# A change to a kernel

A Trainium2 kernel in Tile for eight cores. Each change is traced through the code before it is run; then its result is given, and at the end why.

## The inputs

From the reference program:

~~~python
D_MODEL = 1024
BATCH = 1
SEQ = 512
DEPTH = 2
N_HEADS = 4
HEAD_DIM = D_MODEL // N_HEADS
BLOCK = 128
D_FF = 2816
N_EXPERTS = 8
TOP_K = 2
D_FF_EXPERT = D_FF // 4
PLE_DIM = 256
N_A = DEPTH // 2
N_B = DEPTH - N_A
N_DENSE = (DEPTH + 1) // 2
N_MOE = DEPTH // 2
DEEPNORM_ALPHA = (2.0 * DEPTH) ** 0.25
DEEPNORM_BETA = (8.0 * DEPTH) ** -0.25
FORGET_BIAS_INIT = 2.0
LN_EPS = 1e-5
kernel_name = "yoco_stickbreak_fox_moe_deepnorm"
_drawn_inputs = setup_float32
def setup_float32(seed: int = 0) -> dict:
    key = jax.random.key(0)
    ks = jax.random.split(key, 20)
    d = D_MODEL
    f32 = jnp.float32
    sd = d ** -0.5
    beta = DEEPNORM_BETA
    nrm = lambda k, shape: jax.random.normal(k, shape, f32)
    x = nrm(ks[0], (BATCH, SEQ, d))
    p = nrm(ks[1], (DEPTH, BATCH, SEQ, PLE_DIM))
    qkv_col_scale = jnp.concatenate([jnp.ones((2 * d,), f32), jnp.full((d,), beta, f32)])
    a_w_qkv = nrm(ks[2], (N_A, d, 3 * d)) * sd * qkv_col_scale
    a_w_o = nrm(ks[3], (N_A, d, d)) * sd * beta
    kvf_col_scale = jnp.concatenate([jnp.ones((d,), f32), jnp.full((d,), beta, f32),
                                     jnp.ones((N_HEADS,), f32)])
    kvf_w = nrm(ks[4], (d, 2 * d + N_HEADS)) * sd * kvf_col_scale
    kvf_b_f = FORGET_BIAS_INIT + 0.1 * nrm(ks[5], (N_HEADS,))
    b_w_q = nrm(ks[6], (N_B, d, d)) * sd
    b_w_o = nrm(ks[7], (N_B, d, d)) * sd * beta
    ffn_w_gu = nrm(ks[8], (N_DENSE, d, 2 * D_FF)) * sd
    ffn_w_down = nrm(ks[9], (N_DENSE, D_FF, d)) * (D_FF ** -0.5) * beta
    moe_w_router = nrm(ks[10], (N_MOE, d, N_EXPERTS)) * sd
    moe_w_gu = nrm(ks[11], (N_MOE, N_EXPERTS, d, 2 * D_FF_EXPERT)) * sd
    moe_w_down = nrm(ks[12], (N_MOE, N_EXPERTS, D_FF_EXPERT, d)) * (D_FF_EXPERT ** -0.5) * beta
    ple_w_proj = nrm(ks[13], (DEPTH, PLE_DIM, d)) * (PLE_DIM ** -0.5) * beta
    ple_w_gate = nrm(ks[14], (DEPTH, d, d)) * sd
    ln_g = 1.0 + 0.02 * nrm(ks[15], (DEPTH, 2, d))
    ln_b = 0.02 * nrm(ks[16], (DEPTH, 2, d))
    return {"x": x, "p": p, "a_w_qkv": a_w_qkv, "a_w_o": a_w_o,
            "kvf_w": kvf_w, "kvf_b_f": kvf_b_f, "b_w_q": b_w_q, "b_w_o": b_w_o,
            "ffn_w_gu": ffn_w_gu, "ffn_w_down": ffn_w_down,
            "moe_w_router": moe_w_router, "moe_w_gu": moe_w_gu, "moe_w_down": moe_w_down,
            "ple_w_proj": ple_w_proj, "ple_w_gate": ple_w_gate,
            "ln_g": ln_g, "ln_b": ln_b}
def setup_float32(seed=0):
    import zlib
    import numpy as np
    out = dict(_drawn_inputs(seed))
    spreads = {}
    factors = {'kvf_b_f': 64.0}
    for name, (base, spread) in spreads.items():
        noise = np.random.default_rng([zlib.crc32(name.encode()), seed]).standard_normal(out[name].shape)
        drawn = base * np.exp(spread * noise) if base else spread * noise
        out[name] = jnp.asarray(drawn.astype(out[name].dtype))
    for name, factor in factors.items():
        out[name] = (out[name] * factor).astype(out[name].dtype)
    return out
def setup_inputs():
    return {k: jnp.asarray(v).astype(jnp.bfloat16) for k, v in setup_float32(0).items()}
~~~

## The kernel

This version passes the check below.

~~~python
import numpy as np
import ml_dtypes
import concourse.bass as bass
from concourse import mybir
BF = mybir.dt.bfloat16
F32 = mybir.dt.float32
ACT = mybir.ActivationFunctionType
ALU = mybir.AluOpType
AX = mybir.AxisListType
PSUM = bass.MemoryType.PSUM
G8 = [list(range(8))]
ALPHA = float((2.0 * 2) ** 0.25)
EPS = 1e-5
SCALE = 1.0 / 16.0
NEG = -1.0e30
ALL8 = ("core_a", "core_b", "hbm")
def input_shard_spec():
    return {
        "p": (None, None, ALL8, None),
        "ffn_w_down": (None, ALL8, None),
        "moe_w_gu": (None, ALL8, None, None),
        "moe_w_down": (None, ALL8, None, None),
    }
def _static_consts():
    c = np.zeros((128, 128 * 6 + 64), np.float32)
    i = np.arange(128)
    c[:, 0:128] = np.eye(128)
    c[:, 128:256] = (i[:, None] > i[None, :])
    c[:, 256:384] = 1.0
    c[:, 384:512] = (i[:, None] <= i[None, :])
    c[:, 512:640] = 1.0
    c[:, 640:704] = np.arange(1, 65)[None, :]
    c[:, 704:832] = 1.0 / 1024.0
    return c.astype(ml_dtypes.bfloat16)
def _core_consts():
    out = np.zeros((8, 128, 64 + 256), np.float32)
    for core in range(8):
        p = core % 2
        q = np.arange(64)
        tok = 64 * (q // 32) + 32 * p + q % 32
        out[core, :, 0:64] = (np.arange(128)[:, None] < tok[None, :])
        q = np.arange(128)
        tok = 64 * (q // 32) + 32 * p + q % 32
        out[core, :, 64:320] = np.where(np.arange(256)[None, :] <= tok[:, None], 0.0, NEG)
    return out.reshape(8 * 128, -1).astype(ml_dtypes.bfloat16)
def kernel(tc, ins, outs):
    nc = tc.nc
    out = outs[0]
    x = ins["x"][0]
    V, S, P, T = nc.vector, nc.scalar, nc.gpsimd, nc.tensor
    c_static = nc.inline_tensor(_static_consts(), "c_static")
    c_core = nc.inline_tensor(_core_consts(), "c_core")
    pid_s = nc.sync.partition_id()
    pid_v = nc.vector.partition_id()
    h_s = pid_s // 2
    p_v = pid_v % 2
    ctx = []
    LNEXP = "natural_log_exp_and_others"
    def order(a, b, cls=mybir.DependencyClass.NoSync):
        tc.add_manual_dep(a.ins, b.ins.name, mybir.DependencyInfo(cls, mybir.DependencyReason.DATA), reason="order")
        return a
    def gate_on(dmas, b):
        for d in dmas:
            order(d, b, mybir.DependencyClass.Sync)
    def pool(name, bufs=1, **kw):
        cm = tc.tile_pool(name=name, bufs=bufs, **kw)
        ctx.append(cm)
        return cm.__enter__()
    const = pool("const")
    wts = pool("wts")
    act = pool("act")
    tmp = pool("tmp", bufs=2)
    ex = pool("ex")
    ps = pool("ps", bufs=6, space=PSUM)
    psz = pool("psz", bufs=2, space=PSUM)
    def bank(name="bank", dt=F32):
        n = 512 if dt == F32 else 1024
        return ps.tile([128, n], dt, name=name, tag="bank")
    sc = const.tile([128, 832], BF, name="sc")
    ident_t = const.tile([128, 128], BF, name="ident_t")
    nc.sync.dma_start(out=ident_t[:], in_=c_static[:, 0:128])
    ident = ident_t[:, :]
    tri_tail = sc[:, 128:256]
    ones = sc[:, 256:384]
    ones_avg = sc[:, 704:832]
    x_sb = act.tile([128, 4, 1024], BF, name="x_sb", tag="big8")
    for c in range(4):
        nc.sync.dma_start(out=x_sb[:, c, :], in_=x[c * 128:(c + 1) * 128, :])
    def load(name, shape, src, tag=None):
        t = wts.tile(shape, BF, name=name, tag=tag or name)
        nc.sync.dma_start(out=t[:], in_=src)
        return t
    wqkv = ins["a_w_qkv"][0].rearrange("(k q) n -> q k n", q=128)
    wa = [wts.tile([128, 8, 256], BF, name=f"wa{j}", tag=f"wqkv{j}") for j in range(3)]
    for j in (1, 0, 2):
        nc.sync.dma_start(out=wa[j][:], in_=wqkv[:, :, bass.ds(h_s * 256 + 1024 * j, 256)])
    nc.sync.dma_start(out=sc[:], in_=c_static[:, :])
    cc_t = const.tile([128, 320], BF, name="cc_t")
    nc.sync.dma_start(out=cc_t[:], in_=c_core[bass.ds(pid_s * 128, 128), :])
    maskA = cc_t[:, 0:64]
    maskB = cc_t[:, 64:320]
    lnp = const.tile([64, 128], BF, name="lnp")
    for j, nm in enumerate(("ln_g", "ln_b")):
        nc.sync.dma_start(out=lnp[j * 32:(j + 1) * 32, :], in_=ins[nm].rearrange("i j (k q) -> (i j k) q", q=128))
    p_sb = act.tile([64, 2, 256], BF, name="p_sb")
    nc.sync.dma_start(out=p_sb[:], in_=ins["p"][:, 0].rearrange("l t c -> t l c"))
    def dma(out_, in_):
        return nc.sync.dma_start(out=out_, in_=in_)
    def load8(t, src, n=2):
        v = src.rearrange("(k q) n -> q k n", q=128)
        w = 8 // n
        return [dma(t[:, i * w:(i + 1) * w], v[:, i * w:(i + 1) * w]) for i in range(n)]
    wo_a = wts.tile([128, 8, 1024], BF, name="wo_a", tag="wo")
    load8(wo_a, ins["a_w_o"][0])
    wgu = wts.tile([128, 2, 8, 352], BF, name="wgu")
    gsrc = ins["ffn_w_gu"][0].rearrange("(k q) n -> q k n", q=128)
    for j in range(2):
        dma(wgu[:, j], gsrc[:, :, bass.ds(pid_s * 352 + 2816 * j, 352)])
    wproj = {}
    def load_proj(i):
        wproj[i] = wts.tile([128, 2, 1024], BF, name=f"wproj{i}", tag="wproj")
        return [dma(wproj[i][:], ins["ple_w_proj"][i].rearrange("(k q) n -> q k n", q=128))]
    def exch(name, shape, dt=BF):
        return ex.tile(shape, dt, name=name)
    oA_r = exch("oA_r", [128, 8, 64])
    x1_r = [exch(f"x1_r{h}", [128, 8, 256 + 8 * h]) for h in range(2)]
    yA_r = [exch(f"yA_r{i}", [128, 8, 256]) for i in range(2)]
    x2_r = [exch(f"x2_r{h}", [128, 4, 512]) for h in range(2)]
    oB_r = exch("oB_r", [128, 8, 64])
    allbufs = [oA_r, *x1_r, *yA_r, *x2_r, oB_r]
    ccm = tc.collective(replica_groups=G8, shared_outs=[b[:] for b in allbufs], sems=19)
    cc = ccm.__enter__()
    semi = iter(cc.sems)
    def a2a(dst, src, pat="R p S f -> S p R f"):
        sm = next(semi)
        inc = cc.remote_dma_broadcast_einops(dst[:], src[:], remote_sem=sm, rearrange=pat)
        cc.wait_inc(sm, inc, acquire=[dst[:]])
    def allg(dst, src, pat="R p f -> S p R f"):
        sm = next(semi)
        inc = cc.remote_dma_broadcast_einops(dst[:], src[:], remote_sem=sm, repeat=pat)
        cc.wait_inc(sm, inc, acquire=[dst[:]])
    xT = act.tile([128, 8, 512], BF, name="xT", tag="xT")
    for c in range(4):
        b = bank("tp", BF)
        for k in range(8):
            T.transpose(b[:, k * 128:(k + 1) * 128], x_sb[:, c, k * 128:(k + 1) * 128], ident)
        V.tensor_copy(xT[:, 0:4, c * 128:(c + 1) * 128], b[:, 0:512].rearrange("q (k t) -> q k t", t=128))
        S.copy(xT[:, 4:8, c * 128:(c + 1) * 128], b[:, 512:1024].rearrange("q (k t) -> q k t", t=128))
    pid_t = nc.tensor.partition_id()
    p_t = pid_t % 2
    def own_q(xk):
        return xk.rearrange("q (m s) -> q m s", s=64)[:, :, bass.ds(p_t * 32, 32)]
    def ple_proj(l):
        b = bank("proj")
        for m in range(8):
            for k in range(2):
                T.matmul(b[:, m * 64:(m + 1) * 64], lhsT=wproj[l][:, k, m * 128:(m + 1) * 128], rhs=pT[:, l, k, :],
                         start=(k == 0), stop=(k == 1))
        t = act.tile([128, 512], F32, name=f"proj{l}")
        V.tensor_copy(t[:], b[:])
        return t
    OFF = [0, 256, 448, 576, 640]
    def proj_T(wt, rhs_of_k, n, dst, nm):
        for m in range(2):
            b = bank(nm)
            for k in range(8):
                T.matmul(b[:, 0:n], lhsT=wt[:, k, m * 128:(m + 1) * 128], rhs=rhs_of_k(k), start=(k == 0), stop=(k == 7))
            (V.tensor_copy if m == 0 else S.copy)(dst[:, m, :], b[:, 0:n])
    kT = act.tile([128, 2, 512], BF, name="kT", tag="kT")
    proj_T(wa[1], lambda k: xT[:, k, :], 512, kT, "kTp")
    qT = act.tile([128, 2, 256], BF, name="qT", tag="qT")
    proj_T(wa[0], lambda k: own_q(xT[:, k, :]), 256, qT, "qTp")
    spf = act.tile([128, 640], F32, name="spf")
    spb = act.tile([128, 640], BF, name="spb")
    ls = act.tile([128, 640], F32, name="ls")
    zb = [bank("z0"), bank("z1")]
    zslot = [zb[0][:, 0:256], zb[0][:, 256:448], zb[1][:, 0:128], zb[1][:, 128:192]]
    for kb in range(4):
        for m in range(2):
            T.matmul(zslot[kb], lhsT=kT[:, m, kb * 128:(kb + 1) * 128], rhs=qT[:, m, kb * 64:256], start=(m == 0), stop=(m == 1))
    S.preload_act_table(ACT.Softplus)
    for b, lo, hi in ((zb[0], 0, 448), (zb[1], 448, 640)):
        n = hi - lo
        last = S.activation(spf[:, lo:hi], b[:, 0:n], ACT.Softplus, scale=SCALE)
        V.scalar_tensor_tensor(ls[:, lo:hi], b[:, 0:n], SCALE, spf[:, lo:hi], op0=ALU.mult, op1=ALU.subtract)
        P.tensor_copy(spb[:, lo:hi], spf[:, lo:hi])
    order(S.preload_act_table_set(LNEXP), last)
    for kb in range(4):
        V.tensor_tensor(spb[:, OFF[kb]:OFF[kb] + 64], spf[:, OFF[kb]:OFF[kb] + 64], maskA, op=ALU.mult)
    v_sb = act.tile([128, 4, 256], BF, name="v_sb", tag="v_sb")
    for c in range(4):
        b = bank("vp")
        for k in range(8):
            T.matmul(b[:, 0:256], lhsT=xT[:, k, c * 128:(c + 1) * 128], rhs=wa[2][:, k, :], start=(k == 0), stop=(k == 7))
        (V.tensor_copy if c % 2 == 0 else S.copy)(v_sb[:, c, :], b[:, 0:256])
    tb = [bank("t0"), bank("t1")]
    tslot = [tb[0][:, 0:256], tb[0][:, 256:448], tb[1][:, 0:128], tb[1][:, 128:192]]
    for kb in range(4):
        T.matmul(tslot[kb], lhsT=tri_tail, rhs=spb[:, OFF[kb]:OFF[kb + 1]], start=True, stop=(kb == 3))
        for j in range(kb + 1, 4):
            n = 256 - 64 * j
            T.matmul(tslot[kb][:, (j - kb) * 64:(j - kb) * 64 + n], lhsT=ones, rhs=spb[:, OFF[j]:OFF[j + 1]],
                     start=False, stop=(j == 3))
    aT = act.tile([128, 640], BF, name="aT")
    for b, lo, hi in ((tb[0], 0, 448), (tb[1], 448, 640)):
        V.tensor_tensor(ls[:, lo:hi], ls[:, lo:hi], b[:, 0:hi - lo], op=ALU.subtract)
        S.activation(aT[:, lo:hi], ls[:, lo:hi], ACT.Exp)
    for kb in range(4):
        V.tensor_tensor(aT[:, OFF[kb]:OFF[kb] + 64], aT[:, OFF[kb]:OFF[kb] + 64], maskA, op=ALU.mult)
    def attn_out(lhs, rhs_of, dst, nm):
        osend = act.tile([128, 8, 64], BF, name=nm)
        for m in range(2):
            b = bank("o")
            for kb in range(4):
                T.matmul(b[:, kb * 64:256], lhsT=lhs[:, kb, m * 128:(m + 1) * 128], rhs=rhs_of(kb),
                         start=(kb == 0), stop=(kb == 3))
            (V.tensor_copy if m == 0 else S.copy)(osend[:, :, m * 32:(m + 1) * 32],
                                                  b[:, 0:256].rearrange("q (s t) -> q s t", t=32))
        a2a(dst, osend)
    x0 = act.tile([128, 512], F32, name="x0", tag="xf")
    V.tensor_copy(x0[:].rearrange("q (k t) -> q k t", t=64), xT[:, :, bass.ds(pid_v * 64, 64)])
    lng = const.tile([128, 2, 2, 2, 8], F32, name="lng")
    b = bank("tp", BF)
    T.transpose(b[:, 0:64], lnp[:], ident[0:64, 0:64])
    V.tensor_copy(lng[:].rearrange("q a i j k -> q (a i j k)"), b[:, 0:64])
    pT = act.tile([128, 2, 2, 64], BF, name="pT")
    b = bank("tp", BF)
    for l in range(2):
        for k in range(2):
            T.transpose(b[:, (l * 2 + k) * 64:(l * 2 + k + 1) * 64], p_sb[:, l, k * 128:(k + 1) * 128], ident[0:64, 0:64])
    V.tensor_copy(pT[:].rearrange("q l k t -> q (l k t)"), b[:, 0:256])
    attn_out(v_sb, lambda kb: aT[:, OFF[kb]:OFF[kb + 1]], oA_r, "oA_s")
    first_mm = [None]
    def hv(t, h):
        return t[:, h * 256:(h + 1) * 256].rearrange("q (k t) -> q k t", t=64)
    def zbanks(xf, nm):
        hi = act.tile([128, 512], BF, name=nm + "hi", tag="rhi")
        lo = act.tile([128, 512], BF, name=nm + "lo", tag="rlo")
        S.mul(hi[:], xf[:], ALPHA)
        V.scalar_tensor_tensor(lo[:], xf[:], ALPHA, hi[:], op0=ALU.mult, op1=ALU.subtract)
        bs = []
        for h in range(2):
            b = psz.tile([128, 512], F32, name="zz", tag="zz")
            T.matmul(b[:, 0:256], lhsT=ident, rhs=hi[:, h * 256:(h + 1) * 256], start=True, stop=False)
            T.matmul(b[:, 0:256], lhsT=ident, rhs=lo[:, h * 256:(h + 1) * 256], start=False, stop=False)
            bs.append(b)
        return bs
    def wo_mm(bs, wo, src):
        r = src[:].rearrange("q (h p) (m t) -> q h m p t", p=2, m=2)
        for n in range(8):
            for k in range(8):
                i = T.matmul(bs[n // 4][:, (n % 4) * 64:(n % 4 + 1) * 64], lhsT=wo[:, k, n * 128:(n + 1) * 128],
                             rhs=r[:, k // 2, k % 2], start=False, stop=(k == 7 and n % 4 == 3))
                if n == 0 and k == 0:
                    first_mm[0] = i
    def layer_norm(bs, i, j, nm, nxt, after=None):
        eng = (V, P)
        def par(a, h):
            return lng[:, a, i, j, 4 * h:4 * h + 4].unsqueeze(2).to_broadcast([128, 4, 64])
        def bc(t):
            return t.unsqueeze(1).to_broadcast([128, 4, 64])
        zs = act.tile([128, 2, 8, 64], BF, name="zs", tag="zs")
        zg = [act.tile([128, 4, 64], F32, name=f"zg{h}", tag=f"zg{h}") for h in range(2)]
        st = bank("st")
        for h in range(2):
            src = bs[h][:, 0:256].rearrange("q (k t) -> q k t", t=64)
            V.tensor_copy(zs[:, 0, 4 * h:4 * h + 4], src)
            S.activation(zs[:, 1, 4 * h:4 * h + 4], src, ACT.Square)
            V.tensor_tensor(zg[h][:], src, par(0, h), op=ALU.mult)
            for k in range(4 * h, 4 * h + 4):
                i_st = T.matmul(st[:, 0:128], lhsT=ones_avg, rhs=zs[:, :, k], start=(k == 0), stop=(k == 7))
                if k == 0 and after is not None:
                    order(i_st, after)
        mean = tmp.tile([128, 64], F32, name="mean", tag="mean")
        msq = tmp.tile([128, 64], F32, name="msq", tag="msq")
        rs = tmp.tile([128, 64], F32, name="rs", tag="rs")
        mg = [tmp.tile([128, 4, 64], F32, name=f"mg{h}", tag=f"mg{h}") for h in range(2)]
        S.activation(msq[:], st[:, 0:64], ACT.Square)
        V.tensor_copy(mean[:], st[:, 0:64])
        P.tensor_tensor(mg[1][:], bc(mean), par(0, 1), op=ALU.mult)
        V.tensor_tensor(rs[:], st[:, 64:128], msq[:], op=ALU.subtract)
        V.tensor_scalar(rs[:], rs[:], 0.0, EPS, op0=ALU.max, op1=ALU.add)
        S.activation(rs[:], rs[:], ACT.Ln)
        last = S.activation(rs[:], rs[:], ACT.Exp, scale=-0.5)
        order(S.preload_act_table(nxt), last)
        V.tensor_tensor(mg[0][:], bc(mean), par(0, 0), op=ALU.mult)
        xb = []
        for h in range(2):
            eng[h].tensor_tensor(zg[h][:], zg[h][:], mg[h][:], op=ALU.subtract)
            V.tensor_tensor(zg[h][:], zg[h][:], bc(rs), op=ALU.mult)
            t = act.tile([128, 256], BF, name=f"{nm}b{h}", tag=f"xb{h}")
            V.tensor_tensor(t[:].rearrange("q (k t) -> q k t", t=64), zg[h][:], par(1, h), op=ALU.add)
            xb.append(t)
        def full():
            xf = act.tile([128, 512], F32, name=nm + "f", tag="xf")
            for h in range(2):
                P.tensor_tensor(hv(xf, h), zg[h][:], par(1, h), op=ALU.add)
            return xf
        return xb, full
    zA = zbanks(x0, "x0")
    wo_mm(zA, wo_a, oA_r)
    wdn = wts.tile([128, 3, 1024], BF, name="wdn")
    dsrc = ins["ffn_w_down"][0]
    gate_on([*load_proj(0), dma(wdn[:, 0:2], dsrc[0:256].rearrange("(k q) n -> q k n", q=128)),
             dma(wdn[0:96, 2], dsrc[256:352])], first_mm[0])
    x1b, x1full = layer_norm(zA, 0, 0, "x1", ACT.Silu)
    for h in range(2):
        allg(x1_r[h][:, :, 0:256], x1b[h])
    zA = zbanks(x1full(), "x1")
    projA = ple_proj(0)
    def rview(t, k):
        return t[k // 4][:, :, (k % 4) * 64:(k % 4 + 1) * 64]
    def swiglu(gslice, uslice, ff, src, wd, dst, nm):
        nch = (ff + 127) // 128
        hT = act.tile([128, nch, 512], BF, name=nm + "h", tag="xT")
        for c in range(nch):
            w = min(128, ff - c * 128)
            bg, bu = bank("g"), bank("u")
            for k in range(8):
                mm = T.matmul(bg[0:w, :], lhsT=gslice(k, c * 128, w), rhs=rview(src, k), start=(k == 0), stop=(k == 7))
                if c == 0 and k == 0:
                    first_mm[0] = mm
            for k in range(8):
                T.matmul(bu[0:w, :], lhsT=uslice(k, c * 128, w), rhs=rview(src, k), start=(k == 0), stop=(k == 7))
            sg = tmp.tile([128, 512], BF, name="sg", tag="sg")
            last = S.activation(sg[0:w], bg[0:w, :], ACT.Silu)
            V.tensor_tensor(hT[0:w, c], bu[0:w, :], sg[0:w], op=ALU.mult)
        order(S.preload_act_table_set(LNEXP), last)
        for half in range(2):
            ys = tmp.tile([128, 8, 256], BF, name="ys", tag="ys")
            for m4 in range(4):
                m = half * 4 + m4
                b = bank("y")
                for c in range(nch):
                    w = min(128, ff - c * 128)
                    T.matmul(b[:, :], lhsT=wd[0:w, c, m * 128:(m + 1) * 128], rhs=hT[0:w, c], start=(c == 0), stop=(c == nch - 1))
                (V.tensor_copy if m % 2 == 0 else S.copy)(ys[:, :, m4 * 64:(m4 + 1) * 64],
                                                          b[:, :].rearrange("q (s t) -> q s t", t=64))
            a2a(dst[half], ys)
    first_rs, last_rs = [None], [None]
    def rsum(bs, src):
        for h in range(2):
            for r in range(8):
                i = T.matmul(bs[h][:, 0:256], lhsT=ident, rhs=src[h][:, r, :], start=False, stop=(r == 7))
                if h == 0 and r == 0:
                    first_rs[0] = i
        last_rs[0] = i
    swiglu(lambda k, c, w: wgu[:, 0, k, c:c + w], lambda k, c, w: wgu[:, 1, k, c:c + w], 352, x1_r, wdn, yA_r, "fA")
    kvs = ins["kvf_w"].rearrange("(k q) n -> q k n", q=128)
    wb = wts.tile([128, 8, 256], BF, name="wbk", tag="wqkv1")
    wbv = wts.tile([128, 8, 257], BF, name="wbv", tag="wqkv2")
    wbq = wts.tile([128, 8, 256], BF, name="wbq", tag="wqkv0")
    bf_bc = const.tile([128, 1], BF, name="bf_bc")
    wrt = const.tile([128, 8, 8], BF, name="wrt")
    wpg_a = wts.tile([128, 8, 1024], BF, name="wpg_a", tag="wpg")
    wmgu = wts.tile([128, 8, 1408], BF, name="wmgu")
    wmsrc = ins["moe_w_gu"][0, 0].rearrange("(k q) n -> q k n", q=128)
    with nc.allow_non_contiguous_dma(reason="forget column"):
        gate_on([*load8(wpg_a, ins["ple_w_gate"][0]),
                 dma(wbv[:, :, 0:256], kvs[:, :, bass.ds(h_s * 256 + 1024, 256)]),
                 dma(wbv[:, :, 256:257], kvs[:, :, bass.ds(h_s + 2048, 1)]),
                 dma(wb[:], kvs[:, :, bass.ds(h_s * 256, 256)]),
                 dma(wbq[:], ins["b_w_q"][0].rearrange("(k q) n -> q k n", q=128)[:, :, bass.ds(h_s * 256, 256)]),
                 dma(bf_bc[:], ins["kvf_b_f"][None, bass.ds(h_s, 1)].to_broadcast([128, 1])),
                 dma(wrt[:], ins["moe_w_router"][0].rearrange("(k q) n -> q k n", q=128))], first_mm[0])
    rsum(zA, yA_r)
    gate_on([dma(wmgu[:, 2 * i:2 * i + 2], wmsrc[:, 2 * i:2 * i + 2]) for i in range(4)], first_rs[0])
    y1b, y1full = layer_norm(zA, 0, 1, "y1", ACT.Sigmoid, after=last_rs[0])
    def ple(wg, yb, yfull, proj, nm, after):
        yf = yfull()
        xf = act.tile([128, 512], F32, name=nm + "f", tag="plef")
        for h in range(2):
            b = bank("pg")
            for n in range(4 * h, 4 * h + 4):
                for k in range(8):
                    T.matmul(b[:, (n % 4) * 64:(n % 4 + 1) * 64], lhsT=wg[:, k, n * 128:(n + 1) * 128],
                             rhs=yb[k // 4][:, (k % 4) * 64:(k % 4 + 1) * 64], start=(k == 0), stop=(k == 7))
            cs = slice(h * 256, (h + 1) * 256)
            sg = tmp.tile([128, 256], F32, name="psg", tag="psg")
            last = S.activation(sg[:], b[:, 0:256], ACT.Sigmoid)
            if h == 1:
                order(S.preload_act_table_set(LNEXP), last)
            V.tensor_tensor(sg[:], sg[:], proj[:, cs], op=ALU.mult)
            ob = act.tile([128, 256], BF, name=f"{nm}b{h}", tag=f"plb{h}")
            V.tensor_tensor(ob[:], sg[:], yf[:, cs], op=ALU.add)
            after(h, ob)
            P.tensor_tensor(xf[:, cs], sg[:], yf[:, cs], op=ALU.add)
        return xf
    x2f = ple(wpg_a, y1b, y1full, projA, "x2",
              lambda h, ob: allg(x2_r[h], ob[:].rearrange("q (k t) -> q k t", t=64), "R p k t -> S p k (R t)"))
    zB = zbanks(x2f, "x2")
    def x2k(k):
        return x2_r[k // 4][:, k % 4, :]
    v2 = act.tile([128, 4, 256], BF, name="v2", tag="v_sb")
    ft = act.tile([128, 4], F32, name="ft")
    for c in range(4):
        b = bank("vp")
        for k in range(8):
            mm = T.matmul(b[:, 0:257], lhsT=x2k(k)[:, c * 128:(c + 1) * 128], rhs=wbv[:, k, :],
                     start=(k == 0), stop=(k == 7))
            if c == 0 and k == 0:
                first_mm[0] = mm
        if c == 0:
            wo_b = wts.tile([128, 8, 1024], BF, name="wo_b", tag="wo")
            wpg_b = wts.tile([128, 8, 1024], BF, name="wpg_b", tag="wpg")
            wmdn = wts.tile([128, 6, 1024], BF, name="wmdn")
            msrc = ins["moe_w_down"][0, 0]
            gate_on([*load8(wo_b, ins["b_w_o"][0]),
                     dma(wmdn[:, 0:5], msrc[0:640].rearrange("(k q) n -> q k n", q=128)),
                     dma(wmdn[0:64, 5], msrc[640:704]), *load_proj(1),
                     *load8(wpg_b, ins["ple_w_gate"][1])], first_mm[0])
        V.tensor_copy(ft[:, c:c + 1], b[:, 256:257])
        (V.tensor_copy if c % 2 == 0 else S.copy)(v2[:, c, :], b[:, 0:256])
    bff = const.tile([128, 1], F32, name="bff")
    V.tensor_copy(bff[:], bf_bc[:])
    V.tensor_scalar(ft[:], ft[:], bff[:, 0:1], None, op0=ALU.add)
    fa = act.tile([128, 4], F32, name="fa")
    S.activation(fa[:], ft[:], ACT.Abs)
    S.activation(fa[:], fa[:], ACT.Exp, scale=-1.0)
    S.activation(fa[:], fa[:], ACT.Ln, bias=1.0)
    fm = act.tile([128, 4], F32, name="fm")
    V.tensor_scalar(fm[:], ft[:], -1.0, 0.0, op0=ALU.mult, op1=ALU.max)
    V.tensor_tensor(fm[:], fm[:], fa[:], op=ALU.add)
    V.tensor_scalar(fm[:], fm[:], 16.0, None, op0=ALU.mult)
    lhi = act.tile([128, 4], BF, name="lhi")
    lhf = act.tile([128, 4], F32, name="lhf")
    llo = act.tile([128, 4], BF, name="llo")
    V.tensor_copy(lhi[:], fm[:])
    V.tensor_copy(lhf[:], lhi[:])
    V.tensor_tensor(llo[:], fm[:], lhf[:], op=ALU.subtract)
    lbc = act.tile([128, 4, 2, 128], BF, name="lbc", tag="lbc")
    for j, t in enumerate((lhi, llo)):
        V.tensor_copy(lbc[:, :, j, :], t[:].unsqueeze(2).to_broadcast([128, 4, 128]))
    kT2 = act.tile([128, 2, 512], BF, name="kT2", tag="kT")
    proj_T(wb, x2k, 512, kT2, "kTp")
    qT2 = act.tile([128, 2, 256], BF, name="qT2", tag="qT")
    proj_T(wbq, lambda k: own_q(x2k(k)), 256, qT2, "qTp")
    U = const.tile([128, 512], BF, name="U")
    V.tensor_copy(U[:, 0:128], sc[:, 384:512])
    V.memset(U[:, 128:512], 1.0)
    PT = act.tile([128, 640], BF, name="PT")
    for j in range(2):
        n = 256 * (j + 1)
        b = bank("zB")
        for m in range(2):
            T.matmul(b[:, 0:n], lhsT=qT2[:, m, j * 128:(j + 1) * 128], rhs=kT2[:, m, 0:n], start=(m == 0), stop=False)
        for c in range(2 * (j + 1)):
            for hl in range(2):
                T.matmul(b[:, c * 128:n], lhsT=lbc[:, c, hl, :], rhs=U[:, 0:n - c * 128], start=False, stop=False)
        T.matmul(b[:, n - 256:n], lhsT=ident, rhs=maskB, start=False, stop=True)
        mx = tmp.tile([128, 1], F32, name="mx", tag="mx")
        V.tensor_reduce(mx[:], b[:, 0:n], axis=AX.X, op=ALU.max)
        V.tensor_scalar(mx[:], mx[:], -SCALE, None, op0=ALU.mult)
        pe = act.tile([128, 512], F32, name="pe", tag="psg")
        sm = tmp.tile([128, 1], F32, name="sm", tag="sm")
        S.activation(pe[:, 0:n], b[:, 0:n], ACT.Exp, scale=SCALE, bias=mx[:, 0:1], accum_out=sm[:])
        V.reciprocal(sm[:], sm[:])
        pb = tmp.tile([128, 512], BF, name="pb", tag="pb")
        V.tensor_scalar(pb[:, 0:n], pe[:, 0:n], sm[:, 0:1], None, op0=ALU.mult)
        tpb = bank("ptp", BF)
        for kb in range(2 * (j + 1)):
            T.transpose(tpb[:, kb * 128:(kb + 1) * 128], pb[:, kb * 128:(kb + 1) * 128], ident)
        for kb in range(2 * (j + 1)):
            q0 = max(64 * kb, 128 * j)
            w = 128 * (j + 1) - q0
            V.tensor_copy(PT[:, OFF[kb] + q0 - 64 * kb:OFF[kb] + q0 - 64 * kb + w],
                          tpb[:, kb * 128 + q0 - 128 * j:kb * 128 + q0 - 128 * j + w])
    attn_out(v2, lambda kb: PT[:, OFF[kb]:OFF[kb + 1]], oB_r, "oB_s")
    wo_mm(zB, wo_b, oB_r)
    projB = ple_proj(1)
    x3b, x3full = layer_norm(zB, 1, 0, "x3", ACT.Silu)
    x3k = [x3b[k // 4][:, (k % 4) * 64:(k % 4 + 1) * 64] for k in range(8)]
    b = bank("rt")
    for k in range(8):
        T.matmul(b[0:64, 0:8], lhsT=x3k[k], rhs=wrt[:, k, :], start=(k == 0), stop=(k == 7))
    lg = act.tile([64, 8], F32, name="lg")
    V.tensor_copy(lg[:], b[0:64, 0:8])
    x3tok = act.tile([64, 1024], BF, name="x3tok", tag="v_sb")
    bt = bank("xtk", BF)
    for k in range(8):
        T.transpose(bt[0:64, k * 128:(k + 1) * 128], x3k[k], ident)
    S.copy(x3tok[:], bt[0:64, :])
    srt = act.tile([64, 8], F32, name="srt")
    V.max(srt[:], lg[:])
    sel = act.tile([64, 8], BF, name="sel")
    V.tensor_scalar(sel[:], lg[:], srt[:, 1:2], None, op0=ALU.is_ge)
    b = bank("pos")
    T.matmul(b[0:64, 0:8], lhsT=sc[0:64, 384:448], rhs=sel[:], start=True, stop=True)
    T.matmul(b[:, 8:16], lhsT=ones[0:64, :], rhs=sel[:], start=True, stop=True)
    posm = act.tile([64, 8], F32, name="posm")
    V.tensor_tensor(posm[:], b[0:64, 0:8], sel[:], op=ALU.mult)
    slot = act.tile([64, 4, 8, 16], BF, name="slot", tag="kT")
    def slots(c):
        V.tensor_tensor(slot[:, c], sc[0:64, 640 + c * 16:656 + c * 16].unsqueeze(1).to_broadcast([64, 8, 16]),
                        posm[:].unsqueeze(2).to_broadcast([64, 8, 16]), op=ALU.is_equal)
    xsend = [wts.tile([128, 8, 256], BF, name="xs0", tag="wqkv0"), act.tile([128, 8, 264], BF, name="xs1", tag="big8")]
    xd = [x1_r[0][:], x1_r[1][:]]
    def dispatch(h):
        for k2 in range(4):
            b = bank("xd")
            for k in range(2):
                T.matmul(b[:, k * 256:(k + 1) * 256], lhsT=x3tok[:, (k2 * 2 + k) * 128:(k2 * 2 + k + 1) * 128],
                         rhs=slot[:, 2 * h:2 * h + 2].rearrange("t c e s -> t e c s"), start=True, stop=True)
            i = (V.tensor_copy if k2 % 2 == 0 else S.copy)(
                xsend[h][:, :, k2 * 64:(k2 + 1) * 64].rearrange("q e (k s) -> q e k s", s=32),
                b[:, :].rearrange("q (k e s) -> q e k s", k=2, e=8))
            last_d[0] = i
        a2a(xd[h], xsend[h])
    last_d = [None]
    slots(0)
    slots(1)
    dispatch(0)
    V.tensor_copy(xsend[1][:, :, 256:264], b[:, 8:16].unsqueeze(2).to_broadcast([128, 8, 8]))
    slots(2)
    slots(3)
    dispatch(1)
    zB = zbanks(x3full(), "x3")
    num = act.tile([64, 9], F32, name="num")
    V.tensor_scalar(num[:, 0:8], lg[:], srt[:, 0:1], None, op0=ALU.subtract)
    V.tensor_tensor(num[:, 8:9], srt[:, 1:2], srt[:, 0:1], op=ALU.subtract)
    S.activation(num[:], num[:], ACT.Exp)
    den = act.tile([64, 1], F32, name="den")
    V.tensor_scalar(den[:], num[:, 8:9], 1.0, None, op0=ALU.add)
    V.reciprocal(den[:], den[:])
    gt = act.tile([64, 8], BF, name="gt")
    V.tensor_scalar(gt[:], num[:, 0:8], den[:, 0:1], None, op0=ALU.mult)
    gslot = act.tile([64, 4, 128], BF, name="gslot", tag="qT")
    V.tensor_tensor(gslot[:].rearrange("t c (e s) -> t c e s", s=16), slot[:],
                    gt[:].unsqueeze(1).unsqueeze(3).to_broadcast([64, 4, 8, 16]), op=ALU.mult)
    b = bank("gT", BF)
    for c in range(4):
        T.transpose(b[:, c * 64:(c + 1) * 64], gslot[:, c], ident[0:64, 0:64])
    gT = act.tile([128, 4, 64], BF, name="gT")
    V.tensor_copy(gT[:].rearrange("q c t -> q (c t)"), b[:, 0:256])
    hB = act.tile([128, 2, 6, 256], BF, name="hB", tag="xT")
    yret = [yA_r[i // 2][:].rearrange("q r f -> q (r f)")[:, (i % 2) * 1024:(i % 2) * 1024 + 1024] for i in range(4)]
    ysend = [tmp.tile([128, 2, 1024], BF, name=f"ysend{h}", tag="ys") for h in range(2)]
    def expert_h(h):
        for c in range(6):
            w = min(128, 704 - c * 128)
            bg, bu = bank("g"), bank("u")
            for bb, o in ((bg, 0), (bu, 704)):
                for k in range(8):
                    T.matmul(bb[0:w, 0:256], lhsT=wmgu[:, k, o + c * 128:o + c * 128 + w],
                             rhs=xd[h][:, :, k * 32:(k + 1) * 32].rearrange("q r (c s) -> q c r s", s=16),
                             start=(k == 0), stop=(k == 7))
            sg = tmp.tile([128, 256], BF, name="sg", tag="sg")
            last = S.activation(sg[0:w], bg[0:w, 0:256], ACT.Silu)
            V.tensor_tensor(hB[0:w, h, c], bu[0:w, 0:256], sg[0:w], op=ALU.mult)
        return last
    def expert_y(h, send):
        for c2 in range(2):
            for n in range(2):
                b = bank("y")
                for c in range(6):
                    w = min(128, 704 - c * 128)
                    T.matmul(b[:, :], lhsT=hB[0:w, h, c, c2 * 128:(c2 + 1) * 128], rhs=wmdn[0:w, c, n * 512:(n + 1) * 512],
                             start=(c == 0), stop=(c == 5))
                (V.tensor_copy if n == 0 else S.copy)(ysend[h][:, c2, n * 512:(n + 1) * 512], b[:, :])
            if send:
                a2a(yret[2 * h + c2], ysend[h][:, c2], "R (S s) f -> S (R s) f")
    order(P.memset(ysend[1][:], 0.0), last_d[0])
    mxc = act.tile([1, 1], F32, name="mxc")
    V.tensor_reduce(mxc[:], x1_r[1][0:1, :, 256], axis=AX.X, op=ALU.max)
    flag = act.tile([1, 1], mybir.dt.int32, name="flag")
    V.tensor_copy(flag[:], mxc[:])
    last = expert_h(0)
    ET = mybir.EngineType
    fv = nc.values_load(flag[:], engines=(ET.PE, ET.Activation, ET.DVE), min_val=0, max_val=64)
    with tc.If(fv > 32):
        expert_h(1)
        expert_y(1, False)
    S.preload_act_table_set(LNEXP)
    for c2 in range(2):
        a2a(yret[2 + c2], ysend[1][:, c2], "R (S s) f -> S (R s) f")
    expert_y(0, True)
    for n in range(8):
        for c in (2, 3, 0, 1):
            T.matmul(zB[n // 4][:, (n % 4) * 64:(n % 4 + 1) * 64], lhsT=yret[c][:, n * 128:(n + 1) * 128], rhs=gT[:, c],
                     start=False, stop=(c == 1 and n % 4 == 3))
    y2b, y2full = layer_norm(zB, 1, 1, "y2", ACT.Sigmoid)
    fin_r = [x1_r[0][0:64], x1_r[1][0:64, :, 0:256], x2_r[0][0:64].rearrange("q k (a f) -> q (k a) f", f=256),
             x2_r[1][0:64].rearrange("q k (a f) -> q (k a) f", f=256)]
    def emit(h, ob):
        b = bank("otp", BF)
        for k in range(4):
            T.transpose(b[0:64, k * 128:(k + 1) * 128], ob[:, k * 64:(k + 1) * 64], ident)
        for q in range(2):
            fin = act.tile([64, 256], BF, name=f"fin{h}{q}")
            (V.tensor_copy if q == 0 else S.copy)(fin[:], b[0:64, q * 256:(q + 1) * 256])
            allg(fin_r[2 * h + q], fin)
    ple(wpg_b, y2b, y2full, projB, "fo", emit)
    ccm.__exit__(None, None, None)
    fo = out[0].rearrange("(r t) d -> t r d", t=64)
    for q in range(4):
        nc.sync.dma_start(out=fo[:, :, q * 256:(q + 1) * 256], in_=fin_r[q])
    for cm in reversed(ctx):
        cm.__exit__(None, None, None)
~~~

## The check

Each version is built for the chip and then run in the instruction-level simulator with its race detector on. The run must end, and the outputs must be finite and agree with the reference within bounds. A version can fail by a data race, a semaphore race, a deadlock, NaN or inf, wrong values, a read of memory that it has not written, or a refusal by the build. The simulator fills memory that was never written with NaN and refuses most reads of bytes that still belong to an earlier tile. Tile gives a tile its slot at its first write; tiles of one tag take their slots in the order in which the code first writes them, while other ready work may be reordered; a deadlock over slots is found when the kernel is built. The race detector takes semaphore waits and drains, with what follows from them, as order. Queue order serves between TensorE's matmuls and transposes, except in the row-tile case below; on another engine it does not order a compute instruction's write after an earlier compute instruction's read, whatever the distance. It also counts as data races, when nothing orders them, two engines on one PSUM bank and 32-partition quadrant, reads included; two matmuls from different row tiles of one tiling mode into one bank and quadrant; and two Pool instructions in which different Q7 cores both read or both write the same 16 partitions, the cores being counted from each operand's start partition. A wait on an engine's compute instruction covers its earlier compute instructions. Most reads of SBUF or PSUM bytes last written under another tensor's name are refused, padding included.

## Change 1, to the kernel above

~~~diff
--- before.py
+++ after.py
@@ -112,14 +112,11 @@
         return [dma(t[:, i * w:(i + 1) * w], v[:, i * w:(i + 1) * w]) for i in range(n)]
     wo_a = wts.tile([128, 8, 1024], BF, name="wo_a", tag="wo")
     load8(wo_a, ins["a_w_o"][0])
-    wgu = wts.tile([128, 2, 8, 352], BF, name="wgu")
-    gsrc = ins["ffn_w_gu"][0].rearrange("(k q) n -> q k n", q=128)
-    for j in range(2):
-        dma(wgu[:, j], gsrc[:, :, bass.ds(pid_s * 352 + 2816 * j, 352)])
     wproj = {}
     def load_proj(i):
         wproj[i] = wts.tile([128, 2, 1024], BF, name=f"wproj{i}", tag="wproj")
         return [dma(wproj[i][:], ins["ple_w_proj"][i].rearrange("(k q) n -> q k n", q=128))]
+    load_proj(0)
     def exch(name, shape, dt=BF):
         return ex.tile(shape, dt, name=name)
     oA_r = exch("oA_r", [128, 8, 64])
@@ -157,7 +154,7 @@
                 T.matmul(b[:, m * 64:(m + 1) * 64], lhsT=wproj[l][:, k, m * 128:(m + 1) * 128], rhs=pT[:, l, k, :],
                          start=(k == 0), stop=(k == 1))
         t = act.tile([128, 512], F32, name=f"proj{l}")
-        V.tensor_copy(t[:], b[:])
+        S.copy(t[:], b[:])
         return t
     OFF = [0, 256, 448, 576, 640]
     def proj_T(wt, rhs_of_k, n, dst, nm):
@@ -188,11 +185,13 @@
     for kb in range(4):
         V.tensor_tensor(spb[:, OFF[kb]:OFF[kb] + 64], spf[:, OFF[kb]:OFF[kb] + 64], maskA, op=ALU.mult)
     v_sb = act.tile([128, 4, 256], BF, name="v_sb", tag="v_sb")
-    for c in range(4):
+    def v_chunk(c):
         b = bank("vp")
         for k in range(8):
             T.matmul(b[:, 0:256], lhsT=xT[:, k, c * 128:(c + 1) * 128], rhs=wa[2][:, k, :], start=(k == 0), stop=(k == 7))
         (V.tensor_copy if c % 2 == 0 else S.copy)(v_sb[:, c, :], b[:, 0:256])
+    v_chunk(0)
+    v_chunk(1)
     tb = [bank("t0"), bank("t1")]
     tslot = [tb[0][:, 0:256], tb[0][:, 256:448], tb[1][:, 0:128], tb[1][:, 128:192]]
     for kb in range(4):
@@ -201,6 +200,8 @@
             n = 256 - 64 * j
             T.matmul(tslot[kb][:, (j - kb) * 64:(j - kb) * 64 + n], lhsT=ones, rhs=spb[:, OFF[j]:OFF[j + 1]],
                      start=False, stop=(j == 3))
+    v_chunk(2)
+    v_chunk(3)
     aT = act.tile([128, 640], BF, name="aT")
     for b, lo, hi in ((tb[0], 0, 448), (tb[1], 448, 640)):
         V.tensor_tensor(ls[:, lo:hi], ls[:, lo:hi], b[:, 0:hi - lo], op=ALU.subtract)
@@ -297,17 +298,18 @@
                 P.tensor_tensor(hv(xf, h), zg[h][:], par(1, h), op=ALU.add)
             return xf
         return xb, full
+    projA = ple_proj(0)
     zA = zbanks(x0, "x0")
     wo_mm(zA, wo_a, oA_r)
+    wgu = wts.tile([128, 2, 8, 352], BF, name="wgu")
+    gsrc = ins["ffn_w_gu"][0].rearrange("(k q) n -> q k n", q=128)
+    gate_on([dma(wgu[:, j], gsrc[:, :, bass.ds(pid_s * 352 + 2816 * j, 352)]) for j in range(2)], first_mm[0])
     wdn = wts.tile([128, 3, 1024], BF, name="wdn")
     dsrc = ins["ffn_w_down"][0]
-    gate_on([*load_proj(0), dma(wdn[:, 0:2], dsrc[0:256].rearrange("(k q) n -> q k n", q=128)),
-             dma(wdn[0:96, 2], dsrc[256:352])], first_mm[0])
     x1b, x1full = layer_norm(zA, 0, 0, "x1", ACT.Silu)
     for h in range(2):
         allg(x1_r[h][:, :, 0:256], x1b[h])
     zA = zbanks(x1full(), "x1")
-    projA = ple_proj(0)
     def rview(t, k):
         return t[k // 4][:, :, (k % 4) * 64:(k % 4 + 1) * 64]
     def swiglu(gslice, uslice, ff, src, wd, dst, nm):
@@ -356,7 +358,9 @@
     wmgu = wts.tile([128, 8, 1408], BF, name="wmgu")
     wmsrc = ins["moe_w_gu"][0, 0].rearrange("(k q) n -> q k n", q=128)
     with nc.allow_non_contiguous_dma(reason="forget column"):
-        gate_on([*load8(wpg_a, ins["ple_w_gate"][0]),
+        gate_on([dma(wdn[:, 0:2], dsrc[0:256].rearrange("(k q) n -> q k n", q=128)),
+                 dma(wdn[0:96, 2], dsrc[256:352]),
+                 *load8(wpg_a, ins["ple_w_gate"][0]),
                  dma(wbv[:, :, 0:256], kvs[:, :, bass.ds(h_s * 256 + 1024, 256)]),
                  dma(wbv[:, :, 256:257], kvs[:, :, bass.ds(h_s + 2048, 1)]),
                  dma(wb[:], kvs[:, :, bass.ds(h_s * 256, 256)]),
@@ -366,51 +370,47 @@
     rsum(zA, yA_r)
     gate_on([dma(wmgu[:, 2 * i:2 * i + 2], wmsrc[:, 2 * i:2 * i + 2]) for i in range(4)], first_rs[0])
     y1b, y1full = layer_norm(zA, 0, 1, "y1", ACT.Sigmoid, after=last_rs[0])
-    def ple(wg, yb, yfull, proj, nm, after):
+    def ple(wg, yb, yfull, proj, nm, after, parts=2):
         yf = yfull()
         xf = act.tile([128, 512], F32, name=nm + "f", tag="plef")
-        for h in range(2):
+        w = 8 // parts
+        for h in range(parts):
             b = bank("pg")
-            for n in range(4 * h, 4 * h + 4):
+            for n in range(w):
                 for k in range(8):
-                    T.matmul(b[:, (n % 4) * 64:(n % 4 + 1) * 64], lhsT=wg[:, k, n * 128:(n + 1) * 128],
+                    T.matmul(b[:, n * 64:(n + 1) * 64], lhsT=wg[:, k, (w * h + n) * 128:(w * h + n + 1) * 128],
                              rhs=yb[k // 4][:, (k % 4) * 64:(k % 4 + 1) * 64], start=(k == 0), stop=(k == 7))
-            cs = slice(h * 256, (h + 1) * 256)
-            sg = tmp.tile([128, 256], F32, name="psg", tag="psg")
-            last = S.activation(sg[:], b[:, 0:256], ACT.Sigmoid)
-            if h == 1:
-                order(S.preload_act_table_set(LNEXP), last)
+            cs = slice(h * w * 64, (h + 1) * w * 64)
+            sg = tmp.tile([128, 64 * w], F32, name="psg", tag="psg")
+            last = S.activation(sg[:], b[:, 0:64 * w], ACT.Sigmoid)
             V.tensor_tensor(sg[:], sg[:], proj[:, cs], op=ALU.mult)
-            ob = act.tile([128, 256], BF, name=f"{nm}b{h}", tag=f"plb{h}")
+            ob = act.tile([128, 64 * w], BF, name=f"{nm}b{h}", tag=f"plb{h}")
             V.tensor_tensor(ob[:], sg[:], yf[:, cs], op=ALU.add)
             after(h, ob)
-            P.tensor_tensor(xf[:, cs], sg[:], yf[:, cs], op=ALU.add)
+            if parts == 2:
+                P.tensor_tensor(xf[:, cs], sg[:], yf[:, cs], op=ALU.add)
+        if parts == 2:
+            order(S.preload_act_table_set(LNEXP), last)
         return xf
     x2f = ple(wpg_a, y1b, y1full, projA, "x2",
               lambda h, ob: allg(x2_r[h], ob[:].rearrange("q (k t) -> q k t", t=64), "R p k t -> S p k (R t)"))
     zB = zbanks(x2f, "x2")
     def x2k(k):
         return x2_r[k // 4][:, k % 4, :]
-    v2 = act.tile([128, 4, 256], BF, name="v2", tag="v_sb")
     ft = act.tile([128, 4], F32, name="ft")
+    b = bank("fp")
     for c in range(4):
-        b = bank("vp")
         for k in range(8):
-            mm = T.matmul(b[:, 0:257], lhsT=x2k(k)[:, c * 128:(c + 1) * 128], rhs=wbv[:, k, :],
-                     start=(k == 0), stop=(k == 7))
-            if c == 0 and k == 0:
-                first_mm[0] = mm
-        if c == 0:
-            wo_b = wts.tile([128, 8, 1024], BF, name="wo_b", tag="wo")
-            wpg_b = wts.tile([128, 8, 1024], BF, name="wpg_b", tag="wpg")
-            wmdn = wts.tile([128, 6, 1024], BF, name="wmdn")
-            msrc = ins["moe_w_down"][0, 0]
-            gate_on([*load8(wo_b, ins["b_w_o"][0]),
-                     dma(wmdn[:, 0:5], msrc[0:640].rearrange("(k q) n -> q k n", q=128)),
-                     dma(wmdn[0:64, 5], msrc[640:704]), *load_proj(1),
-                     *load8(wpg_b, ins["ple_w_gate"][1])], first_mm[0])
-        V.tensor_copy(ft[:, c:c + 1], b[:, 256:257])
-        (V.tensor_copy if c % 2 == 0 else S.copy)(v2[:, c, :], b[:, 0:256])
+            mm = T.matmul(b[:, c:c + 1], lhsT=x2k(k)[:, c * 128:(c + 1) * 128], rhs=wbv[:, k, 256:257],
+                          start=(k == 0), stop=(k == 7))
+    V.tensor_copy(ft[:], b[:, 0:4])
+    wo_b = wts.tile([128, 8, 1024], BF, name="wo_b", tag="wo")
+    wpg_b = wts.tile([128, 8, 1024], BF, name="wpg_b", tag="wpg")
+    wmdn = wts.tile([128, 6, 1024], BF, name="wmdn")
+    msrc = ins["moe_w_down"][0, 0]
+    gate_on([*load_proj(1), *load8(wo_b, ins["b_w_o"][0]),
+             dma(wmdn[:, 0:5], msrc[0:640].rearrange("(k q) n -> q k n", q=128)),
+             dma(wmdn[0:64, 5], msrc[640:704])], mm)
     bff = const.tile([128, 1], F32, name="bff")
     V.tensor_copy(bff[:], bf_bc[:])
     V.tensor_scalar(ft[:], ft[:], bff[:, 0:1], None, op0=ALU.add)
@@ -439,35 +439,48 @@
     V.tensor_copy(U[:, 0:128], sc[:, 384:512])
     V.memset(U[:, 128:512], 1.0)
     PT = act.tile([128, 640], BF, name="PT")
-    for j in range(2):
+    zs_ = {}
+    for j in (1, 0):
         n = 256 * (j + 1)
-        b = bank("zB")
+        b = zs_[j] = bank("zB")
         for m in range(2):
             T.matmul(b[:, 0:n], lhsT=qT2[:, m, j * 128:(j + 1) * 128], rhs=kT2[:, m, 0:n], start=(m == 0), stop=False)
         for c in range(2 * (j + 1)):
             for hl in range(2):
                 T.matmul(b[:, c * 128:n], lhsT=lbc[:, c, hl, :], rhs=U[:, 0:n - c * 128], start=False, stop=False)
         T.matmul(b[:, n - 256:n], lhsT=ident, rhs=maskB, start=False, stop=True)
+    v2 = act.tile([128, 4, 256], BF, name="v2", tag="v_sb")
+    pbs = {}
+    for j in (1, 0):
+        n = 256 * (j + 1)
+        b = zs_[j]
         mx = tmp.tile([128, 1], F32, name="mx", tag="mx")
         V.tensor_reduce(mx[:], b[:, 0:n], axis=AX.X, op=ALU.max)
         V.tensor_scalar(mx[:], mx[:], -SCALE, None, op0=ALU.mult)
-        pe = act.tile([128, 512], F32, name="pe", tag="psg")
+        pe = act.tile([128, 512], F32, name="pe", tag="pe")
         sm = tmp.tile([128, 1], F32, name="sm", tag="sm")
         S.activation(pe[:, 0:n], b[:, 0:n], ACT.Exp, scale=SCALE, bias=mx[:, 0:1], accum_out=sm[:])
         V.reciprocal(sm[:], sm[:])
-        pb = tmp.tile([128, 512], BF, name="pb", tag="pb")
+        pb = pbs[j] = tmp.tile([128, 512], BF, name="pb", tag="pb")
         V.tensor_scalar(pb[:, 0:n], pe[:, 0:n], sm[:, 0:1], None, op0=ALU.mult)
+    for c in range(4):
+        b = bank("vp")
+        for k in range(8):
+            mm = T.matmul(b[:, 0:256], lhsT=x2k(k)[:, c * 128:(c + 1) * 128], rhs=wbv[:, k, 0:256],
+                          start=(k == 0), stop=(k == 7))
+        S.copy(v2[:, c, :], b[:, 0:256])
+    for j in (1, 0):
         tpb = bank("ptp", BF)
         for kb in range(2 * (j + 1)):
-            T.transpose(tpb[:, kb * 128:(kb + 1) * 128], pb[:, kb * 128:(kb + 1) * 128], ident)
+            T.transpose(tpb[:, kb * 128:(kb + 1) * 128], pbs[j][:, kb * 128:(kb + 1) * 128], ident)
         for kb in range(2 * (j + 1)):
             q0 = max(64 * kb, 128 * j)
             w = 128 * (j + 1) - q0
-            V.tensor_copy(PT[:, OFF[kb] + q0 - 64 * kb:OFF[kb] + q0 - 64 * kb + w],
-                          tpb[:, kb * 128 + q0 - 128 * j:kb * 128 + q0 - 128 * j + w])
+            (V.tensor_copy if kb % 2 == 0 else S.copy)(PT[:, OFF[kb] + q0 - 64 * kb:OFF[kb] + q0 - 64 * kb + w],
+                                                       tpb[:, kb * 128 + q0 - 128 * j:kb * 128 + q0 - 128 * j + w])
     attn_out(v2, lambda kb: PT[:, OFF[kb]:OFF[kb + 1]], oB_r, "oB_s")
+    projB = ple_proj(1)
     wo_mm(zB, wo_b, oB_r)
-    projB = ple_proj(1)
     x3b, x3full = layer_norm(zB, 1, 0, "x3", ACT.Silu)
     x3k = [x3b[k // 4][:, (k % 4) * 64:(k % 4 + 1) * 64] for k in range(8)]
     b = bank("rt")
@@ -532,6 +545,7 @@
         T.transpose(b[:, c * 64:(c + 1) * 64], gslot[:, c], ident[0:64, 0:64])
     gT = act.tile([128, 4, 64], BF, name="gT")
     V.tensor_copy(gT[:].rearrange("q c t -> q (c t)"), b[:, 0:256])
+    gate_on(load8(wpg_b, ins["ple_w_gate"][1]), last_d[0])
     hB = act.tile([128, 2, 6, 256], BF, name="hB", tag="xT")
     yret = [yA_r[i // 2][:].rearrange("q r f -> q (r f)")[:, (i % 2) * 1024:(i % 2) * 1024 + 1024] for i in range(4)]
     ysend = [tmp.tile([128, 2, 1024], BF, name=f"ysend{h}", tag="ys") for h in range(2)]
@@ -581,15 +595,14 @@
     y2b, y2full = layer_norm(zB, 1, 1, "y2", ACT.Sigmoid)
     fin_r = [x1_r[0][0:64], x1_r[1][0:64, :, 0:256], x2_r[0][0:64].rearrange("q k (a f) -> q (k a) f", f=256),
              x2_r[1][0:64].rearrange("q k (a f) -> q (k a) f", f=256)]
-    def emit(h, ob):
+    def emit(q, ob):
         b = bank("otp", BF)
-        for k in range(4):
+        for k in range(2):
             T.transpose(b[0:64, k * 128:(k + 1) * 128], ob[:, k * 64:(k + 1) * 64], ident)
-        for q in range(2):
-            fin = act.tile([64, 256], BF, name=f"fin{h}{q}")
-            (V.tensor_copy if q == 0 else S.copy)(fin[:], b[0:64, q * 256:(q + 1) * 256])
-            allg(fin_r[2 * h + q], fin)
-    ple(wpg_b, y2b, y2full, projB, "fo", emit)
+        fin = act.tile([64, 256], BF, name=f"fin{q}")
+        V.tensor_copy(fin[:], b[0:64, 0:256])
+        allg(fin_r[q], fin)
+    ple(wpg_b, y2b, y2full, projB, "fo", emit, parts=4)
     ccm.__exit__(None, None, None)
     fo = out[0].rearrange("(r t) d -> t r d", t=64)
     for q in range(4):
~~~

### Trace

1. Hunks in order.
 - Setup: the `wgu` tile and its two loads leave the top; `load_proj(0)` is issued there (tag "wproj").
 - `ple_proj`: evacuation of bank "proj" moves from V to `S.copy`.
 - Layer A values: the loop becomes `v_chunk`; chunks 0 and 1 come before the `t0`/`t1` matmuls, 2 and 3 after.
 - Before `zbanks(x0, ...)`: `projA = ple_proj(0)`. After `wo_mm`: `wgu` is created and loaded, gated on `first_mm[0]`. The `wdn` tile stays; its two loads go.
 - Later `gate_on`: the two `wdn` loads are put at its head.
 - `ple`: gains `parts`, 2 or 4; widths 256 or 128 columns; tags plb0 to plb3; the table preload follows the loop.
 - Forget column: own bank "fp", columns 0 to 3; weight tiles created after it; `wpg_b` no longer loaded there.
 - Layer B attention: order (1, 0), scores, softmax, values and transposes in separate loops; tag "pe" replaces "psg" in `act`; `PT` copies split over V and S.
 - `projB` goes before `wo_mm(zB, ...)`; `wpg_b` loads go after `gT`, gated on `last_d[0]`.
 - `emit`: one `fin` per call, four calls.

2. Early `load_proj(0)`. Who writes `wproj[0]` before `ple_proj(0)`? The call directly below the definition issues `dma(wproj[i][:], ...)`, and `ple_proj(0)` is far later. `load_proj(1)` wants the same single slot and comes after `projA`'s matmuls, the only readers. `pT`, the other operand, is written before `attn_out` of layer A, above `projA`. Order of writes and reads holds.

3. `S.copy(t[:], b[:])`. ScalarE may read PSUM, the output is fp32 in SBUF, all 512 columns were written by m = 0 to 7. Each m is a finished two-matmul group, so a later `start` clears bits and not data. Closed.

4. `v_chunk`. Banks live: `t0`, `t1` and one "vp" at a time, under 6. `v_chunk(2)` and `(3)` write `v_sb[:, 2]` and `[:, 3]` before `attn_out(v_sb, ...)` reads all four. `xT` is still the layer A tile; `hT` takes tag "xT" only in `swiglu`. Closed.

5. `wgu`. It is created and loaded after `wo_mm(zA, ...)`, whose n = 0, k = 0 matmul sets `first_mm[0]`. `order(d, b, Sync)` makes the DMA wait on that matmul. `swiglu`'s `gslice` reads `wgu[:, 0, k, c:c + w]` later in the code, so the write precedes the read. No cycle, since that matmul needs only `oA_r`, `wo_a` and the z banks.

6. `wdn`. Which line now writes it, and where does it stand against the first reader? Before `layer_norm(zA, 0, 0, ...)` there is only `wdn = wts.tile([128, 3, 1024], BF, name="wdn")`. The loads are now the first entries of the list in `gate_on([dma(wdn[:, 0:2], ...), dma(wdn[0:96, 2], dsrc[256:352]), *load8(wpg_a, ...)`, under `with nc.allow_non_contiguous_dma(reason="forget column")`.
 That block follows `kvs = ...`, which follows the line `swiglu(lambda k, c, w: wgu[:, 0, k, c:c + w], ..., 352, x1_r, wdn, yA_r, "fA")`.

7. Is `swiglu` executed at that call, or is its use of `wd` deferred? It is a plain function with no closure returned. With ff = 352, nch = 3: c = 0 w = 128, c = 1 w = 128, c = 2 w = 96. After the gate and up loop it runs `for half in range(2)`, `for m4 in range(4)`, and issues `T.matmul(b[:, :], lhsT=wd[0:w, c, m * 128:(m + 1) * 128], rhs=hT[0:w, c], ...)`. First trip m = 0, c = 0 reads `wdn[0:128, 0, 0:128]`; middle trip m = 4, c = 1 reads `wdn[0:128, 1, 512:640]`; last trip m = 7, c = 2 reads `wdn[0:96, 2, 896:1024]`. In all, 24 matmuls are traced before any instruction writes `wdn`.

8. Could the DMA still run first? Dependencies come from access history in the order the code is traced. The reads find no earlier writer, so no read-after-write edge is made; instead the later DMA must follow the reads. A tile gets its slot at its first write, so at those reads `wdn` holds no written bytes at all. The manual edge only orders the DMA after `first_mm[0]`, the gate matmul at c = 0, k = 0; it does not order the y matmuls behind the DMA. No other line writes "wdn", and no earlier tile of that tag exists. The read of unwritten memory stands on every schedule.

9. `ple` with parts = 4: w = 2, h = 3 reads `wg` columns from (6 + 1) * 128 = 896 to 1024 and `proj` 384 to 512. `xf` is unwritten there, and its return is dropped. With parts = 2 the `wg` slices match the old ones. `fin_r[q]`, q = 0 to 3, receives features 256q to 256q + 255, two transposes of 128. The broadcasts still number four. Closed.

10. Bank "fp": four column groups, each finished before the next `start`, which clears bits only; `V.tensor_copy(ft[:], b[:, 0:4])` reads four written columns. The gate `mm` is the last of them, and the loads wait on it and on slots whose readers are earlier. Closed.

11. Layer B: two "zB" banks stay held, "vp" takes one at a time; `pbs` holds two "pb" tiles in a two-slot tag. `v2` is written in all four chunks before `attn_out`. `tpb` is read by V and S in one bank, and Tile serialises two engines on one bank of a tensor, so no collision. `PT` ranges are disjoint for each `kb` and j.

12. `wpg_b` is loaded after `gT`, before the final `ple`; `last_d[0]` is set by `dispatch(1)`. Tag "wpg" was last read by layer A's `ple`. Fine.

13. Weighing: one fault, the down-projection weights read by `swiglu` before the code loads them. It does not depend on schedule. NaN in `yA_r` would be its consequence had the read been let through, but the unwritten read comes first. Forecast: the version fails on a read of memory never written.

Verdict before the run: it reads memory that it has not written, or goes out of bounds (chance of passing: 3 in 100).

### Result

The version read memory that it had not written, or went out of bounds.

~~~text
concourse.bass_interp.WorkerFailure: Worker process crashed during simulation: 1 (exit code 1), 2 (exit code 1), 3 (exit code 1), 4 (exit code 1), 5 (exit code 1), 6 (exit code 1), 7 (exit code 1), 8 (exit code 1)
Worker 1 raised RuntimeError: Attempt to read data for sbuf tensor wdn_457 (id: 41) accessed memory that's uninitialized
(The other workers' errors are in this exception's `raised`, and on stderr.)
~~~

## Trying a fix

Steps 6 to 8 of the trace found this fault: the message's uninitialized sbuf tensor `wdn_457` is the tile `wdn`, whose two loads the change put after the `swiglu` call that reads it. A repair has to issue both loads, 128-row chunks and 96-row tail, before that call.

~~~diff
--- before.py
+++ after.py
@@ -307,4 +307,6 @@
     wdn = wts.tile([128, 3, 1024], BF, name="wdn")
     dsrc = ins["ffn_w_down"][0]
+    gate_on([dma(wdn[:, 0:2], dsrc[0:256].rearrange("(k q) n -> q k n", q=128)),
+             dma(wdn[0:96, 2], dsrc[256:352])], first_mm[0])
     x1b, x1full = layer_norm(zA, 0, 0, "x1", ACT.Silu)
     for h in range(2):
@@ -359,7 +361,5 @@
     wmsrc = ins["moe_w_gu"][0, 0].rearrange("(k q) n -> q k n", q=128)
     with nc.allow_non_contiguous_dma(reason="forget column"):
-        gate_on([dma(wdn[:, 0:2], dsrc[0:256].rearrange("(k q) n -> q k n", q=128)),
-                 dma(wdn[0:96, 2], dsrc[256:352]),
-                 *load8(wpg_a, ins["ple_w_gate"][0]),
+        gate_on([*load8(wpg_a, ins["ple_w_gate"][0]),
                  dma(wbv[:, :, 0:256], kvs[:, :, bass.ds(h_s * 256 + 1024, 256)]),
                  dma(wbv[:, :, 256:257], kvs[:, :, bass.ds(h_s + 2048, 1)]),
~~~

Both loads now precede the 24 down-projection matmuls in the code, so Tile makes those reads wait for them. Their gate is the first `wo_mm` matmul, which needs nothing from `wdn`, so no cycle arises, and no tile is added. The build had already completed. What remains is a fault hidden behind the first one, in the reordered layer B attention or in `ple` with `parts=4`; their slots, column ranges and broadcast counts appear sound, so passing is likely. Chance of passing: 90 in 100.

The patched version passed the check.

The run confirms that the reordered loads suffice for this check; the patched version was not run on a chip. The patch cures the fault: both loads again precede `swiglu`, gated on the first `wo_mm` matmul. It gives up only the later start of the `wdn` loads.

## Why change 1 failed

Tile takes dependencies from the order in which instructions are traced, so a read with no writer before it waits for none, and a manual edge on the DMA only delays it. The rule comes from Tile's access history and the check's text. Before the change the loads stood in the `gate_on` list after `wo_mm(zA, wo_a, oA_r)`, ahead of `swiglu`. A chip would be exposed too (not run): by the code the down product would use whatever bytes the buffer held before the loads.

The trace in hindsight. The forecast before the first run was right. Steps 6 to 8 decided it, and they hold. One figure in step 9 is short: at h = 3 the columns 896 to 1024 of `wg` are those of n = 1 alone, and with n = 0 the part reads 768 to 1024. Its conclusion is not touched. The patched version keeps the rest of change 1, so its pass settles the doubts of steps 2 to 5 and 9 to 12 for the simulator, though no run tested those hunks one by one. The trace named no second fault, and the run showed none.

To carry over. When a change defers a load by moving it into a later gated group, check that the load still stands before the call that reads the tile in trace order: a gate delays a DMA and cannot pull it ahead of a reader already traced.
